# A change to a kernel

A Trainium2 kernel in Tile for eight cores. Each change is traced through the code before it is run; then its result is given, and at the end why.

## The inputs

From the reference program:

~~~python
D_MODEL = 1024
BATCH = 1
SEQ = 512
DEPTH = 2
CTX_LEN = 256
GRID_W = 64
HEAD_DIM = 64
GLA_HEADS = 4
GLA_DK = 32
GLA_DV = 64
GLA_RANK = 16
GLA_TAU = 16.0
GLA_CHUNK = 64
NAT_HEADS = 4
NAT_WIN_ROWS = 8
NAT_WIN_COLS = 16
SWA_Q_HEADS = 8
SWA_KV_HEADS = 2
SWA_WINDOW = 128
SWA_BLOCK = SWA_WINDOW
ROPE_BASE = 10000.0
N_EXPERTS = 16
EXPERT_FF = 1024
CAPACITY_FACTOR = 2
NORM_EPS = 1e-6
GLA_WIDTH = GLA_HEADS * GLA_DV
NAT_WIDTH = NAT_HEADS * HEAD_DIM
SWA_WIDTH = SWA_Q_HEADS * HEAD_DIM
MIX_WIDTH = GLA_WIDTH + NAT_WIDTH + SWA_WIDTH
KV_WIDTHS = (GLA_HEADS * GLA_DK, GLA_WIDTH, GLA_RANK, GLA_RANK, NAT_WIDTH, NAT_WIDTH, SWA_KV_HEADS * HEAD_DIM, SWA_KV_HEADS * HEAD_DIM)
Q_WIDTHS = (GLA_HEADS * GLA_DK, GLA_WIDTH, NAT_WIDTH, SWA_WIDTH)
KV_WIDTH = sum(KV_WIDTHS)
IN_WIDTH = KV_WIDTH + sum(Q_WIDTHS)
kernel_name = 'hybrid_dit_gla_natten_swa_ecmoe'
_drawn_inputs = setup_float32
def setup_float32(seed: int = 0) -> dict:
    key = jax.random.key(0)
    ks = jax.random.split(key, 18)
    def nrm(k, shape, scale):
        return jax.random.normal(k, shape, jnp.float32) * scale
    return {
        'x': nrm(ks[0], (BATCH, SEQ, D_MODEL), 1.0),
        'c': nrm(ks[1], (BATCH, D_MODEL), 1.0),
        'ctx': nrm(ks[2], (BATCH, CTX_LEN, D_MODEL), 1.0),
        'c_ctx': nrm(ks[3], (D_MODEL,), 1.0),
        'w_mod': nrm(ks[4], (DEPTH, D_MODEL, 6 * D_MODEL), 0.5 * D_MODEL ** -0.5),
        'b_mod': nrm(ks[5], (DEPTH, 6 * D_MODEL), 0.02),
        'norm_gains': 1.0 + nrm(ks[6], (DEPTH, 4, D_MODEL), 0.05),
        'w_in': nrm(ks[7], (DEPTH, D_MODEL, IN_WIDTH), D_MODEL ** -0.5),
        'w_out': nrm(ks[8], (DEPTH, MIX_WIDTH, D_MODEL), MIX_WIDTH ** -0.5),
        'gla_a_up': nrm(ks[9], (DEPTH, 2, GLA_RANK, GLA_HEADS * GLA_DK), GLA_RANK ** -0.5),
        'gla_a_bias': 1.0 + nrm(ks[10], (DEPTH, 2, GLA_HEADS * GLA_DK), 0.5),
        'gla_norm': 1.0 + nrm(ks[11], (DEPTH, GLA_DV), 0.05),
        'nat_rpb': nrm(ks[12], (DEPTH, NAT_HEADS, 2 * NAT_WIN_ROWS - 1, 2 * NAT_WIN_COLS - 1), 0.02),
        'swa_sink': nrm(ks[13], (DEPTH, SWA_Q_HEADS), 0.5),
        'w_router': nrm(ks[14], (DEPTH, D_MODEL, N_EXPERTS), D_MODEL ** -0.5),
        'w_gate': nrm(ks[15], (DEPTH, N_EXPERTS, D_MODEL, EXPERT_FF), D_MODEL ** -0.5),
        'w_up': nrm(ks[16], (DEPTH, N_EXPERTS, D_MODEL, EXPERT_FF), D_MODEL ** -0.5),
        'w_down': nrm(ks[17], (DEPTH, N_EXPERTS, EXPERT_FF, D_MODEL), EXPERT_FF ** -0.5),
    }
def setup_float32(seed=0):
    import zlib
    import numpy as np
    out = dict(_drawn_inputs(seed))
    spreads = {}
    factors = {'nat_rpb': 8.0, 'swa_sink': 8.0}
    for name, (base, spread) in spreads.items():
        noise = np.random.default_rng([zlib.crc32(name.encode()), seed]).standard_normal(out[name].shape)
        drawn = base * np.exp(spread * noise) if base else spread * noise
        out[name] = __import__('jax').numpy.asarray(drawn.astype(out[name].dtype))
    for name, factor in factors.items():
        out[name] = (out[name] * factor).astype(out[name].dtype)
    return out
def setup_inputs():
    return {k: jnp.asarray(v).astype(jnp.bfloat16) for k, v in setup_float32(0).items()}
~~~

## The kernel

This version passes the check below. Parts that the changes do not touch are left out, as marked.

~~~python
import numpy as np
import concourse.bass as bass
from concourse import mybir
F32 = mybir.dt.float32
F16 = mybir.dt.float16
BF = mybir.dt.bfloat16
ACT = mybir.ActivationFunctionType
ALU = mybir.AluOpType
AX = mybir.AxisListType
NEG = -30000.0
ALL = ("core_a", "core_b", "hbm")
GROUPS = [list(range(8))]
def input_shard_spec():
    return {
        "x": (None, ALL, None),
        "ctx": (None, ALL, None),
        "w_mod": (None, None, ALL),
        "b_mod": (None, ALL),
        "w_gate": (None, ALL, None, None),
        "w_up": (None, ALL, None, None),
        "w_down": (None, ALL, None, None),
    }
def _tables():
# ... lines 24 to 127 left out
    t["iota"] = np.tile(np.arange(64, dtype=np.float32), (128, 1))
# ... lines 129 to 142 left out
    def pack(parts, dt):
        n = sum(p.shape[-1] for p in parts)
        out = np.zeros((8, 128, n), dt)
        o = 0
        for p in parts:
            p = np.broadcast_to(p, (8,) + p.shape) if p.ndim == 2 else p
            out[:, :p.shape[1], o:o + p.shape[2]] = p
            o += p.shape[2]
        return out.reshape(1024, n)
    f32 = [("ident32", 0), ("cumf", 0), ("cumb", 0), ("rev", 0), ("slotm", 1), ("reset", 0), ("esel", 1), ("iota", 0), ("erow", 1)]
    f16 = [("gsel", 1), ("bsel", 1), ("ident16", 0), ("natsel", 1), ("rope", 1), ("swam", 1), ("glam", 0), ("rsum", 0)]
# ... lines 154 to 166 left out
    t["offs"] = offs
    return t
def kernel(tc, ins, outs):
    nc = tc.nc
    from contextlib import ExitStack
    with ExitStack() as st:
        _body(tc, nc, ins, outs, st)
def _body(tc, nc, ins, outs, st):
    V, S, PE, G = nc.vector, nc.scalar, nc.tensor, nc.gpsimd
# ... lines 176 to 184 left out
    T = _tables()
    offs = T["offs"]
    misc = px.tile([128, 512], F32, name="misc")
    turn = [0]
    def small():
        turn[0] = (turn[0] + 1) % 4
        return misc[:, 64 * turn[0]:64 * turn[0] + 64]
    def busy(n, on=None, bank=None, rows_=128, wts=None):
        for _ in range(n):
            gate(PE.matmul(misc[:] if bank is None else bank, lhsT=id16[:, 0:rows_] if wts is None else wts[:, 0:rows_], rhs=tab("swam") if wts is None else wts[:, 0:512], start=True, stop=True), on)
    def mm(shape, dt=F32, nm="mm"):
        return pm.tile(shape, dt, name=nm, tag="mm")
    def big(shape, dt=F32, nm="big"):
        return pb.tile(shape, dt, name=nm, tag="big")
    def gate(d, on):
        if on is not None:
            tc.add_manual_dep(d.ins, on.ins.name, mybir.DependencyInfo(mybir.DependencyClass.Sync, mybir.DependencyReason.DATA), reason="pace")
    gb = sp.tile([48, 2, 128], BF, name="gb")
    bb = sp.tile([7, 2, 128], BF, name="bb")
    rb = sp.tile([120, 4, 32], BF, name="rb")
# ... lines 205 to 207 left out
    cs = sp.tile([128, 2, 8], BF, name="cs")
# ... lines 209 to 211 left out
    def load_mod(l, on=None):
        wm = wp.tile([128, 8, 768], BF, name=f"wm{l}", tag="wd0")
        src = ins["w_mod"][l, :, :].rearrange("(p k) n -> p k n", p=128)
        for hh in range(0, 8, 2):
            gate(nc.sync.dma_start(out=wm[:, hh:hh + 2, :], in_=src[:, hh:hh + 2, :]), on)
        wms.append(wm)
# ... lines 218 to 222 left out
    x = sp.tile([96, 1024], F32, name="x")
    xb = sp.tile([96, 1024], BF, name="xb", tag="hx")
    tF16 = sp.tile([128, T["F16"].shape[1]], F16, name="tF16")
    tF32 = sp.tile([128, T["F32"].shape[1]], F32, name="tF32")
    tBF = sp.tile([128, T["BF"].shape[1]], BF, name="tBF")
    ts = sp.tile([24, 576], F16, name="ts")
    oh = sp.tile([128, 16, 64], F16, name="oh", tag="B8")
# ... lines 230 to 242 left out
    def tab(name, rows=128):
        o, w = offs[name]
        if name == "modsel":
            return ts[:]
        src = tF32 if name in ("ident32", "cumf", "cumb", "rev", "slotm", "reset", "esel", "iota", "erow") else tF16
        return src[0:rows, o:o + w]
    id16, id32 = tab("ident16"), tab("ident32")
    rope, swam = tab("rope", 64), tab("swam")
# ... lines 251 to 255 left out
    tiel, tiec = tBF[:, 0:560], tBF[:, 560:832]
    ones32 = sp.tile([128, 96], F32, name="ones32")
    G.memset(ones32[:], 1.0)
    eps = sp.tile([128, 1], F32, name="eps")
    V.memset(eps[:], 1e-6)
    V.tensor_copy(out=x[:], in_=xb[:])
    se = sp.tile([128, 16], F32, name="se")
    sT = sp.tile([128, 2, 8], F16, name="sT")
    csf = cs[:].rearrange("p j k -> p (j k)")
    S.activation(out=se[:], in_=csf, func=ACT.Exp, scale=-1.0)
    V.tensor_scalar(out=se[:], in0=se[:], scalar1=1.0, scalar2=None, op0=ALU.add)
    V.reciprocal(out=se[:], in_=se[:])
    V.tensor_tensor(out=sT[:].rearrange("p j k -> p (j k)"), in0=se[:], in1=csf, op=ALU.mult)
    MR = [sp.tile([24, 8, 128], F16, name=f"MR{l}") for l in range(2)]
    def make_mod(l):
        if l == 0:
            gp_, ps = mm([128, 12])[:], mm([128, 6, 2])[:]
        else:
            gp_, ps = misc[:, 256:268], misc[:, 272:284].rearrange("p (t j) -> p t j", j=2)
        PE.matmul(gp_, lhsT=gb[:, l, :], rhs=gsel, start=True, stop=True)
        mg = sp.tile([128, 12], F32, name="mg", tag="mg")
        V.tensor_copy(out=mg[:], in_=gp_)
        PE.matmul(ps.rearrange("p t j -> p (t j)"), lhsT=bb[:, l, :], rhs=bsel, start=True, stop=False)
        for k in range(8):
            for t in range(6):
                PE.matmul(ps[:, t, :], lhsT=wms[l][:, k, 128 * t:128 * t + 128], rhs=sT[:, :, k], start=False, stop=(k == 7 and t == 5))
        return ps, mg
    def share_mod(l, ps, mg):
        m32 = sp.tile([128, 12], F32, name="m32", tag="m32")
        mh = sp.tile([128, 24], F16, name="mh", tag="mh")
        V.tensor_tensor(out=m32[:], in0=ps.rearrange("p t j -> p (t j)"), in1=mg[:], op=ALU.mult)
        V.tensor_copy(out=mh[:, 0:12], in_=m32[:])
        V.tensor_tensor(out=mh[:, 12:24], in0=m32[:], in1=mh[:, 0:12], op=ALU.subtract)
        tp = mm([24, 128], F16)
        PE.transpose(tp[:], mh[:], id16)
        mrow = sp.tile([24, 128], F16, name=f"mrow{l}")
        mop = V.tensor_copy(out=mrow[:], in_=tp[:])
        with tc.collective(replica_groups=GROUPS, shared_outs=[MR[l][:]], sems=1) as cc:
            i1 = cc.remote_dma_broadcast_einops(MR[l][:], mrow[:], remote_sem=cc.sems[0], repeat="R p n -> S p R n")
            cc.wait_inc(cc.sems[0], i1, acquire=[MR[l][:]])
        return mop
    def one(shape=(128, 512)):
        return pb.tile(list(shape), F32, name="one", tag="big")
    W = {}
    def load_in(l, on=None, part=None):
        if part in (None, 0):
            W["in", l] = wp.tile([128, 8, 2336], BF, name=f"win{l}", tag="win")
        wi = W["in", l]
        src = ins["w_in"][l, :, :].rearrange("(k p) n -> p k n", p=128)
        for i, (c0, c1) in enumerate(((416, 800), (800, 1184), (0, 416), (1184, 1312), (1824, 2336), (1312, 1824))):
            if part is None or part == (0, 1, 2, 2, 2, 3)[i]:
                gate(nc.sync.dma_start(out=wi[:, :, c0:c1], in_=src[:, :, c0:c1]), on)
    def load_w(l, key, on=None, n=2):
        tg, nm, e = {"out": ("wd1", "w_out", None), "g0": ("wg0", "w_gate", 0), "u0": ("wu0", "w_up", 0), "d0": ("wd0", "w_down", 0),
                     "g1": ("win", "w_gate", 1), "u1": (None, "w_up", 1), "d1": ("wd1", "w_down", 1)}[key]
        if key == "g1":
            gu = wp.tile([128, 2, 8, 1024], BF, name=f"gu{l}", tag="win")
            W["g1", l] = gu[:, 0]
            W["u1", l] = gu[:, 1]
        elif key != "u1":
            W[key, l] = wp.tile([128, 8, 1024], BF, name=f"{key}_{l}", tag=tg)[:]
        w = W[key, l]
        src = (ins[nm][l, :, :] if e is None else ins[nm][l, e, :, :]).rearrange("(k p) n -> p k n", p=128)
        for k in range(0, 8, n):
            gate(nc.sync.dma_start(out=w[:, k:k + n, :], in_=src[:, k:k + n, :]), on)
    load_in(0, part=0)
    mrow_op = share_mod(0, *make_mod(0))
    load_in(0, mrow_op, part=1)
    nc.sync.dma_start(out=tF16[:, nE:], in_=dF16[bass.ds(spid * 128, 128), nE:])
    bias = sp.tile([128, 2, 2, 512], F16, name="bias")
    tp = mm([128, 64])
    PE.matmul(tp[:], lhsT=rb[:].rearrange("p g d -> p (g d)"), rhs=natsel, start=True, stop=True)
    rH = sp.tile([128, 2, 4, 8], F16, name="rH")
    V.tensor_copy(out=rH[:].rearrange("d h x r -> d x h r"), in_=tp[:].rearrange("d (x h r) -> d x h r", h=2, r=8))
    pss = [big([128, 2, 16, 32]) for _ in range(2)]
    for a in range(16):
        for hp in range(2):
            for b in range(4):
                PE.matmul(pss[b // 2][64 * hp:64 * hp + 64, b % 2, a, :], lhsT=oh[32 * b:32 * b + 32, a, :], rhs=rH[32 * b:32 * b + 32, hp, :, :], start=True, stop=True, tile_position=(32 * b, 64 * hp))
    bv = bias[:].rearrange("p l i (b r a) -> p b (l i) r a", b=4, r=8)
    for b in range(4):
        i_ = pss[b // 2][:, b % 2].rearrange("p a (x r) -> p x r a", r=8)
        if b % 2 == 0:
            V.tensor_copy(out=bv[:, b], in_=i_)
        else:
            S.activation(out=bv[:, b], in_=i_, func=ACT.Copy)
    qbd = sp.tile([128, 2, 2, 64], F16, name="qbd")
    G.memset(qbd[:], 0.0)
    qcbd = sp.tile([128, 2, 2, 32], F16, name="qcbd")
    G.memset(qcbd[:], 0.0)
    qsL = sp.tile([128, 2, 4, 64], F16, name="qsL")
    G.memset(qsL[:], 0.0)
    qcs = sp.tile([128, 2, 4, 32], F16, name="qcs")
    G.memset(qcs[:], 0.0)
    qb = sp.tile([128, 2, 4, 96], F32, name="qb")
    G.memset(qb[:], 0.0)
    qi = sp.tile([128, 2, 4, 96], F16, name="qi")
    G.memset(qi[:], 0.0)
    Pg = sp.tile([96, 2, 4, 96], F16, name="Pg")
    G.memset(Pg[:], 0.0)
    Wup = sp.tile([33, 2, 256], BF, name="Wup")
    G.memset(Wup[:], 0.0)
    gaT = sp.tile([33, 96], F16, name="gaT")
    G.memset(gaT[:], 1.0)
    ones = sp.tile([1, 128], F16, name="ones")
    G.memset(ones[:], 1.0)
    sinkc = sp.tile([128, 2, 4], F16, name="sinkc")
    sinkx = sp.tile([128, 2, 2], F16, name="sinkx")
    sinkr = sp.tile([1, 16], BF, name="sinkr")
    gng = sp.tile([96, 2, 64], BF, name="gng")
    wr = sp.tile([128, 2, 8, 16], BF, name="wr")
    def sink_setup():
        sps = mm([128, 2, 8])
        PE.matmul(sps[:].rearrange("p l h -> p (l h)"), lhsT=ones[:], rhs=sinkr[:], start=True, stop=True)
        for hp in range(2):
            V.tensor_copy(out=sinkc[64 * hp:64 * hp + 64], in_=sps[64 * hp:64 * hp + 64].rearrange("p l (i h) -> p l i h", h=2)[:, :, :, hp])
        for hp in range(4):
            V.tensor_copy(out=sinkx[32 * hp:32 * hp + 32], in_=sps[32 * hp:32 * hp + 32].rearrange("p l (g h) -> p l g h", h=4)[:, :, :, hp])
    def rstd_of(src, n, ncols, rows, tagp):
        r = rp.tile([rows, ncols], F32, name="rstd", tag="rstd" + tagp)
        S.activation(out=r[:], in_=src, func=ACT.Ln, scale=1.0 / n, bias=eps[0:rows, :])
        S.activation(out=r[:], in_=r[:], func=ACT.Exp, scale=-0.5)
        return r
    def sumsq(src, rows):
        junk = sp.tile([96, 1024], F16, name="junk", tag="junk")
        ss = rp.tile([96, 1], F32, name="ss", tag="ss")
        S.activation(out=junk[0:rows, :], in_=src, func=ACT.Square, accum_out=ss[0:rows, :])
        return ss
    def mod_rows(l, j, alloc=(mm, mm)):
        out = []
        for hf in range(2):
            ps = alloc[hf]([96, 512])
            for i in range(4 * hf, 4 * hf + 4):
                R_, t = divmod(8 * j + i, 6)
                last = PE.matmul(ps[:, 128 * (i - 4 * hf):128 * (i - 4 * hf) + 128], lhsT=modsel[:, t, :], rhs=MR[l][:, R_, :], start=True, stop=True)
            out.append(ps)
        return out, last
    def mods(l, ph):
        A, first = mod_rows(l, 3 * ph + 1)
        SH, _ = mod_rows(l, 3 * ph, (mm, one))
        return A, SH, first
    def mods_post(l, ph):
        GP = sp.tile([96, 1024], F16, name=f"GP{l}{ph}", tag="GP")
        ps, _ = mod_rows(l, 3 * ph + 2)
        for hf in range(2):
            S.activation(out=GP[:, 512 * hf:512 * hf + 512], in_=ps[hf][:], func=ACT.Copy)
        return GP
    HV = (slice(0, 512), slice(512, 1024))
    def rstd_bias(parts, rows, first):
        b = rp.tile([96, 1], F32, name="rb_", tag="rb_")
        V.tensor_scalar(out=b[0:rows], in0=parts[0:rows, first:first + 1], scalar1=1.0 / 1024, scalar2=1e-6, op0=ALU.mult, op1=ALU.add)
        return b
    qop = [None]
    def rstd2(parts, rows, b, second):
        q = rp.tile([96, 1], F32, name="rs_", tag="rs_")
        S.activation(out=q[0:rows], in_=parts[0:rows, second:second + 1], func=ACT.Ln, scale=1.0 / 1024, bias=b[0:rows])
        qop[0] = S.activation(out=q[0:rows], in_=q[0:rows], func=ACT.Exp, scale=-0.5)
        return q[0:rows]
    def sq_half(src, parts, hf, rows):
        junk = sp.tile([96, 512], F16, name="junk", tag="junk")
        return S.activation(out=junk[0:rows, :], in_=src, func=ACT.Square, accum_out=parts[0:rows, hf:hf + 1])
    def residual(ops, GP, rows, sw=1, out=None):
        parts = rp.tile([96, 2], F32, name="pa", tag="pa")
        t = sp.tile([96, 1024], F32, name="t", tag="t")
# ... lines 420 to 425 left out
        p2 = rp.tile([96, 2], F32, name="pa", tag="pa")
        for hf in range(2):
            d = V.scalar_tensor_tensor(out=(x if out is None else out)[0:rows, HV[hf]], in0=t[0:rows, HV[hf]], scalar=q, in1=x[0:rows, HV[hf]], op0=ALU.mult, op1=ALU.add)
        return p2, d
    def prenorm(A, SH, rows, out, parts):
        t = sp.tile([96, 1024], F32, name="t", tag="t")
        for hf in range(2):
            sq_half(x[0:rows, HV[hf]], parts, hf, rows)
            if hf == 1:
                b = rstd_bias(parts, rows, 0)
            V.tensor_tensor(out=t[0:rows, HV[hf]], in0=x[0:rows, HV[hf]], in1=A[hf][0:rows, :], op=ALU.mult)
        q = rstd2(parts, rows, b, 1)
        for hf in range(2):
            V.scalar_tensor_tensor(out=out[0:rows, HV[hf]], in0=t[0:rows, HV[hf]], scalar=q, in1=SH[hf][0:rows, :], op0=ALU.mult, op1=ALU.add)
        return q
    def make_router(l):
        at = mm([128, 2, 8, 2])
# ... lines 443 to 446 left out
        asb = sp.tile([128, 2, 8, 2], F32, name="asb", tag="asb")
        V.tensor_copy(out=asb[:], in_=at[:])
        WA = sp.tile([128, 2, 8, 2, 16], F32, name="WA", tag="WA")
        for i in range(2):
            for j in range(2):
                G.tensor_tensor(out=WA[:, i, :, j, :], in0=wr[:, l, :, :], in1=asb[:, i, :, j].unsqueeze(2).broadcast_to([128, 8, 16]), op=ALU.mult)
        return WA
    def router_cst(WA):
        cp = mm([96, 2, 16])
        for k in range(8):
            PE.matmul(cp[:], lhsT=ones32[:, 0:96], rhs=WA[:, 1, k, :, :], start=(k == 0), stop=(k == 7))
        cst = sp.tile([96, 16], F32, name="cst", tag="cst")
        V.tensor_copy(out=cst[0:64], in_=cp[0:64, 0, :])
        V.tensor_copy(out=cst[64:96], in_=cp[64:96, 1, :])
        return cst
    for l in range(2):
        two = l == 0
        rows = 96 if two else 64
        if l == 0:
# ... lines 466 to 468 left out
            for d in range(2):
                gate(nc.gpsimd.dma_start(out=Wup[16 * d:16 * d + 16, :, 128 * d:128 * d + 128], in_=ins["gla_a_up"][:, d, :, :].rearrange("l r n -> r l n")), mrow_op)
            gate(nc.gpsimd.dma_start(out=Wup[32:33, :, :], in_=ins["gla_a_bias"][:, :, :].rearrange("l d n -> l (d n)").unsqueeze(0)), mrow_op)
            gate(nc.gpsimd.dma_start(out=sinkr[:], in_=ins["swa_sink"][:, :].rearrange("l h -> (l h)").unsqueeze(0)), mrow_op)
            gate(nc.gpsimd.dma_start(out=gng[:], in_=ins["gla_norm"][:, :].unsqueeze(0).broadcast_to([96, 2, 64])), mrow_op)
        wi = W["in", l]
        h16 = sp.tile([96, 1024], F16, name="h16", tag="h16")
        if l == 0:
            parts = rp.tile([96, 2], F32, name="pa", tag="pa")
        prenorm(A, SH, 96, h16, parts)
        tp = mm([128, 8, 96], F16)
        hT = sp.tile([128, 8, 96], F16, name="hT", tag="hT")
# ... lines 481 to 488 left out
        def proj(c0, n):
            ps = mm([96, 512])
            for k in range(8):
                PE.matmul(ps[:, 0:n], lhsT=hT[:, k, :], rhs=wi[:, k, c0:c0 + n], start=(k == 0), stop=(k == 7))
            return ps
        k16 = sp.tile([96, 384], F16, name="k16", tag="k16")
        v16 = sp.tile([96, 384], F16, name="v16", tag="v16")
        q16 = sp.tile([96, 768], F16, name="q16", tag="h16")
        def do_rope(dst, ps, c0, nh):
            src = ps[0:64, c0:c0 + 64 * nh]
            tt = sp.tile([64, 2, 512], F16, name="tt", tag="t")
# ... lines 500 to 513 left out
        ps = proj(928, 256)
# ... lines 515 to 517 left out
        ps = proj(416, 512)
        V.tensor_copy(out=k16[:, 0:256], in_=ps[:, 0:256])
        S.activation(out=v16[:, 0:256], in_=ps[:, 256:512], func=ACT.Copy)
        ps = proj(0, 416)
        gk = sp.tile([96, 128], F32, name="gk", tag="gk")
        ga = sp.tile([96, 32], F32, name="ga", tag="ga")
        gv16 = sp.tile([96, 256], F16, name="gv16", tag="gv16")
        V.tensor_copy(out=gk[:], in_=ps[:, 0:128])
        V.tensor_copy(out=ga[:], in_=ps[:, 384:416])
        S.activation(out=gv16[:], in_=ps[:, 128:384], func=ACT.Copy)
        kT = sp.tile([128, 3, 96], F16, name="kT", tag="junk")
# ... lines 529 to 532 left out
        KT = sp.tile([128, 8, 288], F16, name="KT", tag="B9")
        VV = sp.tile([128, 6, 384], F16, name="VV", tag="C4")
        VL, VC = VV[:, 0:4, :], VV[:, 4:6, :]
# ... lines 536 to 549 left out
        V.tensor_copy(out=gaT[0:32, :], in_=tp[:])
# ... lines 551 to 553 left out
        la = sp.tile([96, 256], F32, name="la", tag="lA")
        lt = sp.tile([96, 256], F32, name="lt", tag="lt")
# ... lines 556 to 558 left out
        V.scalar_tensor_tensor(out=la[:], in0=zp, scalar=0.0, in1=lt[:], op0=ALU.min, op1=ALU.subtract)
        for d in range(2):
            PE.matmul(rps[:, 128 * d:128 * d + 128], lhsT=rev[:, 96 * d:96 * d + 96], rhs=la[:, 128 * d:128 * d + 128], start=True, stop=True)
        ekd = sp.tile([96, 2, 128], F32, name="ekd", tag="eg")
        S.activation(out=ekd[:].rearrange("p d k -> p (d k)"), in_=rps, func=ACT.Exp)
        kd = sp.tile([96, 2, 128], F16, name="kd", tag="kd")
        V.tensor_tensor(out=kd[:], in0=ekd[:], in1=gk[:].unsqueeze(1).broadcast_to([96, 2, 128]), op=ALU.mult)
# ... lines 566 to 569 left out
        E4 = sp.tile([128, 4, 2, 96], F32, name="E4", tag="mlo")
        e1, e2, e2p, e2m = (E4[:, i_] for i_ in range(4))
        S.activation(out=e1[:], in_=cps[:, :, 0:96], func=ACT.Exp)
        V.tensor_scalar(out=e2[:], in0=cps[:, :, 96:192], scalar1=-80.0, scalar2=80.0, op0=ALU.max, op1=ALU.min)
        S.activation(out=e2p[:], in_=e2[:], func=ACT.Exp)
        S.activation(out=e2m[:], in_=e2[:], func=ACT.Exp, scale=-1.0)
        smsg = sp.tile([128, 264], F16, name="smsg", tag="smsg")
# ... lines 577 to 580 left out
        V.tensor_copy(out=smsg[:, 0:256], in_=stp.rearrange("p s f -> p (s f)"))
        shi = smsg[:, 256:260].rearrange("p (d k) -> p d k", d=2)
        slo = smsg[:, 260:264].rearrange("p (d k) -> p d k", d=2)
        V.tensor_scalar(out=shi, in0=cps[:, :, 192:194], scalar1=NEG, scalar2=None, op0=ALU.max)
        V.scalar_tensor_tensor(out=slo, in0=cps[:, :, 192:194], scalar=NEG, in1=shi, op0=ALU.max, op1=ALU.subtract)
        GS = sp.tile([128, 8, 264], F16, name="GS", tag="B8")
# ... lines 587 to 592 left out
        ps = proj(1824, 512)
        qr = sp.tile([96, 512], F16, name="qr", tag="la")
# ... lines 595 to 600 left out
        ps = proj(1184, 128)
        gq = sp.tile([96, 128], F32, name="gq", tag="gq")
        V.tensor_scalar(out=gq[:], in0=ps[:, 0:128], scalar1=float(32 ** -0.5), scalar2=None, op0=ALU.mult)
# ... lines 604 to 611 left out
        gw = sp.tile([96, 256], F32, name="gw", tag="gw")
        pg = {}
        def p_nat():
            pg["n"] = proj(1568, 256)
        def p_natq():
            S.activation(out=q16[:, 0:256], in_=pg["n"][:, 0:256], func=ACT.Copy)
        def p_natT():
            tp = pg["t"] = mm([128, 2, 96], F16)
            for i in range(2):
                PE.transpose(tp[:, i, :], q16[:, 128 * i:128 * i + 128], id16[0:96, 0:96])
        def p_natc():
            tp = pg["t"]
            for hp in range(2):
                p_ = slice(64 * hp, 64 * hp + 64)
                V.tensor_scalar(out=qbd[p_, :, hp, :], in0=tp[p_, :, 0:64], scalar1=0.125, scalar2=None, op0=ALU.mult)
                if two:
                    V.tensor_scalar(out=qcbd[p_, :, hp, :], in0=tp[p_, :, 64:96], scalar1=0.125, scalar2=None, op0=ALU.mult)
        def p_gate(k0, k1):
            if k0 == 0:
                pg["g"] = mm([96, 512])
            for k in range(k0, k1):
                PE.matmul(pg["g"][:, 0:256], lhsT=hT[:, k, :], rhs=wi[:, k, 1312:1568], start=(k == 0), stop=(k == 7))
        def p_silu():
            ps = pg["g"]
            eg = sp.tile([96, 256], F32, name="eg", tag="eg")
            S.activation(out=eg[:], in_=ps[:, 0:256], func=ACT.Exp, scale=-1.0)
            S.activation(out=eg[:], in_=eg[:], func=ACT.Ln, bias=1.0)
            S.activation(out=eg[:], in_=eg[:], func=ACT.Exp, scale=-1.0)
            pg["e"] = eg
        def p_gw():
            V.tensor_tensor(out=gw[:], in0=pg["g"][:, 0:256], in1=pg["e"][:], op=ALU.mult)
            G.tensor_tensor(out=gw[:].rearrange("p (h d) -> p h d", h=4), in0=gw[:].rearrange("p (h d) -> p h d", h=4), in1=gng[:, l, :].unsqueeze(1).broadcast_to([96, 4, 64]), op=ALU.mult)
        kqT = sp.tile([128, 2, 96], F32, name="kqT", tag="kqT")
        ktl = sp.tile([128, 2, 96], F32, name="ktl", tag="ktl")
        gm = glam.rearrange("p (d h i) -> p d h i", d=2, h=4)
        def l_transpose():
            tp = mm([128, 2, 96])
            PE.transpose(tp[:, 0, :], gk[:], id32[0:96, 0:96])
            PE.transpose(tp[:, 1, :], gq[:], id32[0:96, 0:96])
            V.tensor_copy(out=kqT[:], in_=tp[:])
            V.tensor_tensor(out=ktl[:], in0=e2m[:], in1=kqT[:, 0:1, :].broadcast_to([128, 2, 96]), op=ALU.mult)
        def l_queries():
            for h in range(4):
                G.tensor_tensor(out=qb[32 * h:32 * h + 32, :, h, :], in0=e2p[32 * h:32 * h + 32, :, :], in1=kqT[32 * h:32 * h + 32, 1:2, :].broadcast_to([32, 2, 96]), op=ALU.mult)
            for h in range(4):
                G.tensor_tensor(out=qi[32 * h:32 * h + 32, :, h, :], in0=e1[32 * h:32 * h + 32, :, :], in1=kqT[32 * h:32 * h + 32, 1:2, :].broadcast_to([32, 2, 96]), op=ALU.mult)
        l_transpose()
        l_queries()
        WA = make_router(l)
        def l_scores(d):
            ps = mm([96, 4, 96])
            PE.matmul(ps[0:64, :, 0:64], lhsT=ktl[:, d, 0:64], rhs=qb[:, d, :, 0:64], start=True, stop=True)
            if two:
                PE.matmul(ps[64:96, :, 64:96], lhsT=ktl[:, d, 64:96], rhs=qb[:, d, :, 64:96], start=True, stop=True)
            V.tensor_tensor(out=Pg[0:64, d, :, 0:64], in0=ps[0:64, :, 0:64], in1=gm[0:64, d, :, :], op=ALU.mult)
            if two:
                V.tensor_tensor(out=Pg[64:96, d, :, 64:96], in0=ps[64:96, :, 64:96], in1=gm[64:96, d, :, 0:32], op=ALU.mult)
        mixT = sp.tile([128, 8, 96], F16, name="mixT", tag="hT")
        KTv = KT[:].rearrange("d r (i t) -> d r i t", i=3)
        def keys(i, p_, lat):
            return KTv[p_, :, i, 0:64 if lat else 96].rearrange("d r (b a) -> d b r a", a=16) if lat else KTv[p_, :, i, 64:96].rearrange("d r (b a) -> d b r a", a=16)
        every = slice(0, 128)
        tiles = [("s", 0), ("s", 1), ("s", 2), ("s", 3)] + [("cs", 0), ("cs", 1)] * two + [("n", 0), ("n", 1)] + [("cn", 0)] * two
        nt = len(tiles)
        D = [{} for _ in range(nt)]
        def t_score(j, n=0):
            kind, i = tiles[j]
            d = D[j]
            ps = d["ps"] = big([128, 1024])
            busy(n, bank=ps[:, 0:512])
            half = lambda g: slice(64 * g, 64 * g + 64)
            if kind == "s":
# ... lines 684 to 704 left out
        def t_max(j):
            d = D[j]
            d["nm"] = rp.tile([128, 1], F32, name="nm", tag="nm")
            V.tensor_reduce(out=d["nm"][:], in_=d["ps"][:, 0:d["n"]], axis=AX.X, op=ALU.max, negate=True)
        def t_exp(j):
            d = D[j]
            d["P"] = rp.tile([128, 769], F16, name="P", tag="P")
            d["sm"] = rp.tile([128, 1], F32, name="sm", tag="sm")
            S.activation(out=d["P"][:, 0:d["n"]], in_=d["ps"][:, 0:d["n"]], func=ACT.Exp, bias=d["nm"][:], scale=1.0, accum_out=d["sm"][:])
        def t_norm(j):
            d = D[j]
            sm, P = d["sm"], d["P"]
            V.reciprocal(out=sm[:], in_=sm[:])
            V.tensor_scalar(out=P[:, 0:d["nk"]], in0=P[:, 0:d["nk"]], scalar1=sm[:], scalar2=None, op0=ALU.mult)
        def t_transpose(j):
            d = D[j]
            d["tp"] = mm([128, 6, 128], F16)
            for b in range(d["nk"] // 128):
                PE.transpose(d["tp"][:, b, :], d["P"][:, 128 * b:128 * b + 128], id16)
        def t_copy(j):
            d = D[j]
            d["PT"] = rp.tile([128, 6, 128], F16, name="PT", tag="PT")
            nb = d["nk"] // 128
            S.activation(out=d["PT"][:, 0:nb].rearrange("p b q -> p (b q)"), in_=d["tp"][:, 0:nb].rearrange("p b q -> p (b q)"), func=ACT.Copy)
        def t_out(j):
# ... lines 730 to 732 left out
            PT = d["PT"]
# ... lines 734 to 745 left out
        def t_mix(j):
            kind, i = tiles[j]
            op = D[j]["op"]
            if kind in ("s", "n"):
                V.tensor_copy(out=mixT[:, (4 + i) if kind == "s" else (2 + i), 0:64], in_=op)
            else:
                t0 = 4 + 2 * i if kind == "cs" else 2
                V.tensor_copy(out=mixT[:, t0:t0 + 2, 64:96], in_=op.rearrange("p (i q) -> p i q", i=2))
        g = {}
        nk = 2 if two else 1
        def g_weights():
            S4 = sp.tile([128, 4, 8], F32, name="S4", tag="S4")
            come = V.tensor_tensor(out=S4[:], in0=GS[:, :, 256:260].rearrange("p r c -> p c r"), in1=GS[:, :, 260:264].rearrange("p r c -> p c r"), op=ALU.add)
            vv = sp.tile([128, 4, 16], F32, name="vv", tag="vv")
            sv = slotm.rearrange("p (m t s) -> p m t s", m=2, t=4)
            V.tensor_tensor(out=vv[:].rearrange("p (k d) s -> p k (d s)", k=2), in0=S4[:].rearrange("p c r -> p (c r)").unsqueeze(1).broadcast_to([128, 2, 32]), in1=sv[:, 0, :, :].rearrange("p (k d) s -> p k (d s)", k=2), op=ALU.mult)
            vi = sp.tile([128, 4, 16], F32, name="vi", tag="vi")
            V.tensor_tensor_scan(out=vi[:].rearrange("p t s -> p (t s)"), data0=reset, data1=vv[:].rearrange("p t s -> p (t s)"), initial=0.0, op0=ALU.mult, op1=ALU.add)
            wv = g["wv"] = sp.tile([128, 4, 16], F32, name="wv", tag="wv")
# ... lines 765 to 770 left out
            S.activation(out=wv[:], in_=wv[:], func=ACT.Exp)
            return come
        def g_prod(d):
            if d == 0:
                g["lat"] = sp.tile([128, 2, 16, 64], F16, name="prl", tag="t")
                if two:
                    g["ctx"] = sp.tile([128, 2, 8, 64], F16, name="prc", tag="mhi")
            for hf in range(2):
                c = 2 * d + (1 if (hf == 0) == (d == 0) else 0)
                (V if two or d == 0 else G).tensor_tensor(out=g["lat"][:, d, 8 * hf:8 * hf + 8, :], in0=GS[:, :, 64 * c:64 * c + 64], in1=g["wv"][:, d, 8 * hf:8 * hf + 8].unsqueeze(2).broadcast_to([128, 8, 64]), op=ALU.mult)
            if two:
                c = 2 * d + 1
                G.tensor_tensor(out=g["ctx"][:, d], in0=GS[:, :, 64 * c:64 * c + 64], in1=g["wv"][:, 2 + d, 8 * d:8 * d + 8].unsqueeze(2).broadcast_to([128, 8, 64]), op=ALU.mult)
        def g_comb():
            cb = g["cb"] = mm([128, 2, 2, 64])
            for s_ in range(16):
                PE.matmul(cb[:, 0], lhsT=id16, rhs=g["lat"][:, :, s_, :], start=(s_ == 0), stop=(s_ == 15))
            if two:
                for s_ in range(8):
                    PE.matmul(cb[:, 1], lhsT=id16, rhs=g["ctx"][:, :, s_, :], start=(s_ == 0), stop=(s_ == 7))
        def g_diag():
            sb = g["sb"] = sp.tile([128, 2, 2, 64], F16, name="sbd", tag="sbd")
            S.activation(out=sb[:, 0:nk], in_=g["cb"][:, 0:nk], func=ACT.Copy)
        def g_inter():
            ip = g["ip"] = mm([96, 256])
            for h in range(4):
                for k_, (r0, r1) in enumerate(((0, 64), (64, 96))[0:nk]):
                    for d in range(2):
                        PE.matmul(ip[r0:r1, 64 * h:64 * h + 64], lhsT=qi[:, d, h, r0:r1], rhs=g["sb"][:, k_, d, :], start=(d == 0), stop=False, skip_group_check=True)
                for d in range(2):
                    PE.matmul(ip[0:rows, 64 * h:64 * h + 64], lhsT=Pg[0:rows, d, h, 0:rows], rhs=gv16[0:rows, 64 * h:64 * h + 64], start=False, stop=d == 1, skip_group_check=True)
        def g_sq():
            osq = g["osq"] = sp.tile([96, 256], F32, name="osq", tag="la")
            S.activation(out=osq[0:rows], in_=g["ip"][0:rows], func=ACT.Square)
            gt = g["gt"] = sp.tile([96, 256], F32, name="gt", tag="lt")
            V.tensor_tensor(out=gt[0:rows], in0=g["ip"][0:rows], in1=gw[0:rows], op=ALU.mult)
            oss = g["oss"] = sp.tile([96, 4], F32, name="oss", tag="oss")
            V.tensor_reduce(out=oss[0:rows], in_=osq[0:rows].rearrange("p (h d) -> p h d", h=4), axis=AX.X, op=ALU.add)
            g["r"] = rstd_of(oss[0:rows, :], 64, 4, rows, "g")
        def g_norm():
            gmix = g["gmix"] = sp.tile([96, 256], F16, name="gmix", tag="gmix")
            V.tensor_tensor(out=gmix[0:rows].rearrange("p (h d) -> p h d", h=4), in0=g["gt"][0:rows].rearrange("p (h d) -> p h d", h=4), in1=g["r"][:].unsqueeze(2).broadcast_to([rows, 4, 64]), op=ALU.mult)
        def g_mixT():
            tp = mm([128, 2, 96], F16)
            for i in range(2):
                PE.transpose(tp[:, i, 0:rows], g["gmix"][0:rows, 128 * i:128 * i + 128], id16[0:rows, 0:rows])
            V.tensor_copy(out=mixT[:, 0:2, 0:rows], in_=tp[:, :, 0:rows])
        yo = {}
        def w_out(k, first=False, last=False):
            for hf in range(2):
                PE.matmul(yo["p"][hf][0:rows, :], lhsT=mixT[:, k, 0:rows], rhs=W["out", l][:, k, 512 * hf:512 * hf + 512], start=first, stop=last)
        g0 = 3
        ET = mybir.EngineType
        with tc.manual_schedule(engines={ET.PE, ET.Activation, ET.DVE}):
            for it in range(nt + 3):
                if it < nt:
                    t_score(it, 2 if it >= nt - 3 else 0)
                elif it == nt:
                    yo["p"] = [one([96, 512])]
                    busy(4, bank=yo["p"][0][:], rows_=96)
                elif it == nt + 1:
                    yo["p"].append(one([96, 512]))
                    busy(2, bank=yo["p"][0][:], rows_=96)
                if it == 0:
                    p_nat()
# ... lines 836 to 865 left out
                if it == nt + 1:
                    GP = mods_post(l, 0)
# ... lines 868 to 892 left out
                    g_inter()
                    g_sq()
                elif it == g0 + 5:
                    g_norm()
            g_mixT()
            for k in (2, 3, 0, 1):
                w_out(k, last=(k == 1))
        yp = yo["p"]
        parts, _ = residual(yp, GP, rows)
        A, SH, _ = mods(l, 1)
        if two:
            mod1 = make_mod(1)
        hx = sp.tile([96, 1024], F16, name="hx", tag="hx")
        tpb = big([128, 8, 128])
        xT = sp.tile([128, 8, 96], F32, name="xT", tag="mhi")
        for k in range(8):
            PE.transpose(tpb[:, k, 0:rows], x[0:rows, 128 * k:128 * k + 128], id32[0:rows, 0:rows])
        q = prenorm(A, SH, rows, hx, parts)
        for hf in range(2):
            S.activation(out=xT[:, 4 * hf:4 * hf + 4, 0:rows], in_=tpb[:, 4 * hf:4 * hf + 4, 0:rows], func=ACT.Copy)
        lq = mm([96, 2, 16])
        for k in range(8):
            PE.matmul(lq[0:rows, 0:rows // 32 - 1, :], lhsT=xT[:, k, 0:rows], rhs=WA[:, 0, k, 0:rows // 32 - 1, :], start=(k == 0), stop=(k == 7))
        lp = sp.tile([96, 16], F32, name="lp", tag="lp")
        for j, (r0, r1) in enumerate(((0, 64), (64, 96))[0:2 if two else 1]):
            V.scalar_tensor_tensor(out=lp[r0:r1], in0=lq[r0:r1, j, :], scalar=q[r0:r1], in1=cst[r0:r1], op0=ALU.mult, op1=ALU.add)
        nm = rp.tile([96, 1], F32, name="nmr", tag="nmr")
        sm = rp.tile([96, 1], F32, name="smr", tag="smr")
        aff = sp.tile([96, 16], F32, name="aff", tag="aff")
        V.tensor_reduce(out=nm[0:rows], in_=lp[0:rows, :], axis=AX.X, op=ALU.max, negate=True)
        ai = S.activation(out=aff[0:rows], in_=lp[0:rows, :], func=ACT.Exp, bias=nm[0:rows], scale=1.0, accum_out=sm[0:rows])
        with tc.issue_after(ai.ins):
            S.preload_act_table_set("silu_and_others")
        V.reciprocal(out=sm[0:rows], in_=sm[0:rows])
        V.tensor_scalar(out=aff[0:rows], in0=aff[0:rows], scalar1=sm[0:rows], scalar2=None, op0=ALU.mult)
        tp = mm([16, 96])
        PE.transpose(tp[:, 0:rows], aff[0:rows, :], id32[0:rows, 0:rows])
        affT = sp.tile([16, rows], F32, name=f"affT{l}", tag="affT")
        V.tensor_copy(out=affT[:], in_=tp[:, 0:rows])
        AT = sp.tile([16, 8, rows], F32, name=f"AT{l}", tag="mlo")
        HL = sp.tile([128, 4, 1024], F16, name="HL", tag="B9")
        HC = sp.tile([128, 2, 1024], F16, name="HC", tag="C4")
        nbt = 6 if two else 4
        AC = sp.tile([128, nbt, 16], F32, name=f"AC{l}", tag="AC")
        so = [AT[:], AC[:], HL[:]] + ([HC[:]] if two else [])
        with tc.collective(replica_groups=GROUPS, shared_outs=so, sems=4) as cc:
            i1 = cc.remote_dma_broadcast_einops(AT[:], affT[:], remote_sem=cc.sems[0], repeat="R e t -> S e R t")
            i4 = cc.remote_dma_broadcast_einops(AC[:, 0:4, :], aff[0:64, :], remote_sem=cc.sems[3], repeat="R (b a) f -> S (R a) b f", sizes={"a": 16})
            if two:
                i4 += cc.remote_dma_broadcast_einops(AC[:, 4:6, :], aff[64:96, :], remote_sem=cc.sems[3], repeat="R (b a) f -> S (R a) b f", sizes={"a": 16})
            i2 = cc.remote_dma_broadcast_einops(HL[:], hx[0:64, :], remote_sem=cc.sems[1], repeat="R (b a) f -> S (R a) b f", sizes={"a": 16})
            if two:
                i3 = cc.remote_dma_broadcast_einops(HC[:], hx[64:96, :], remote_sem=cc.sems[2], repeat="R (b a) f -> S (R a) b f", sizes={"a": 16})
            cc.wait_inc(cc.sems[0], i1, acquire=[AT[:]])
            cc.wait_inc(cc.sems[3], i4, acquire=[AC[:]])
            cc.wait_inc(cc.sems[1], i2, acquire=[HL[:]])
            if two:
                cc.wait_inc(cc.sems[2], i3, acquire=[HC[:]])
        groups = [(0, 4, 64, 512, tiel)] + ([(1, 2, 32, 256, tiec)] if two else [])
        Sel = {}
        ns = 96 if two else 64
        am = sp.tile([128, nbt, 2, 16], F32, name=f"am{l}", tag="am")
        acolt = sp.tile([128, nbt, 2], F32, name=f"acol{l}", tag="acol")
        a16t = sp.tile([128, nbt, 2], F16, name=f"a16{l}", tag="a16")
        V.tensor_tensor(out=am[:], in0=AC[:].unsqueeze(2).broadcast_to([128, nbt, 2, 16]), in1=erow.rearrange("p (e f) -> p e f", e=2).unsqueeze(1).broadcast_to([128, nbt, 2, 16]), op=ALU.mult)
        got = V.tensor_reduce(out=acolt[:], in_=am[:], axis=AX.X, op=ALU.add)
# ... lines 959 to 963 left out
        for kind, nb, cap, ntok, tie in groups:
            b0 = 0 if kind == 0 else 4
            acol, a16 = acolt[:, b0:b0 + nb, :], a16t[:, b0:b0 + nb, :]
            rank = sp.tile([128, 2, 4], F32, name="rank", tag=f"rank{kind}")
            sel = sp.tile([128, 2, 4, cap], F16, name="sel", tag=["la", "kd"][kind])
            Sel[kind] = (acol, a16, rank, sel)
        rowps = {}
        def rows_of(e):
            for kind, nb, cap, ntok, tie in groups:
                t0, tpc = (64, 32) if kind else (0, 64)
                rowp = rowps[e, kind] = mm([128, 512]) if e == 1 else one()
                PE.matmul(rowp[:, 0:ntok], lhsT=esel[:, e:e + 1].broadcast_to([16, 128]), rhs=AT[:, :, t0:t0 + tpc], start=True, stop=True)
        def select(e):
            for kind, nb, cap, ntok, tie in groups:
                t0 = 0 if kind == 0 else 64
                tpc = 64 if kind == 0 else 32
                acol, a16, rank, sel = Sel[kind]
                pad = 16 * (nb - 1)
                rowp = rowps[e, kind]
                for b in range(nb):
                    junk = rp.tile([128, 512], F16, name="jk", tag="P")
                    V.scalar_tensor_tensor(out=junk[:, 0:ntok], in0=rowp[:, 0:ntok], scalar=acol[:, b, e:e + 1], in1=tie[:, pad - 16 * b:pad - 16 * b + ntok], op0=ALU.subtract, op1=ALU.is_gt, accum_out=rank[:, e, b:b + 1])
                for b in range(nb):
                    (G if e == 1 and kind == 0 else V).tensor_scalar(out=sel[:, e, b, :], in0=iota[:, 0:cap], scalar1=rank[:, e, b:b + 1], scalar2=None, op0=ALU.is_equal)
        sgA = sp.tile([128, 512], F16, name="sgA", tag="eg")
        sgB = sp.tile([96, 256], F16, name="sgB", tag="gq")
        gcA = sp.tile([128, 1], F32, name="gcA", tag="gcA")
        gcB = sp.tile([96, 1], F32, name="gcB", tag="gcB")
        ysA = sp.tile([128, 1024], F16, name="ysA", tag="ysb")
        ysB = sp.tile([96, 1024], F16, name="ysB", tag="h16")
        if not two:
            yT = sp.tile([128, 8, 2, 64], F16, name="yT", tag="t")
# ... lines 996 to 998 left out
        def place(e, kind):
            return (64 * e, 64, sgA, gcA, ysA) if kind == 0 else (64 - 64 * e, 32, sgB, gcB, ysB)
        def gather(e):
            xsT = sp.tile([128, 8, ns], F16, name=f"xsT{l}{e}", tag=["mhi", "hT"][e])
            first = None
            for kp in range(2):
                xp = mm([128, 4, ns])
                for kk in range(4):
                    k = 4 * kp + kk
                    for kind, nb, cap, ntok, tie in groups:
                        H = HL if kind == 0 else HC
                        r0 = 64 * kind
                        for b in range(nb):
                            m_ = PE.matmul(xp[:, kk, r0:r0 + cap], lhsT=H[:, b, 128 * k:128 * k + 128], rhs=Sel[kind][3][:, e, b, :], start=(b == 0), stop=(b == nb - 1))
                            first = m_
                o_, i_ = xsT[:, 4 * kp:4 * kp + 4].rearrange("p k s -> p (k s)"), xp[:].rearrange("p k s -> p (k s)")
                S.activation(out=o_, in_=i_, func=ACT.Copy)
            return xsT, first
        def slots(e):
            for kind, nb, cap, ntok, tie in groups:
                r0, n, sg_, gc, ys = place(e, kind)
                gp = mm([128, 1])
                tp = mm([128, 512], F16)
                acol, a16, rank, sel = Sel[kind]
                for b in range(nb):
                    PE.matmul(gp[r0:r0 + cap, :], lhsT=sel[:, e, b, :], rhs=a16[:, b, e:e + 1], start=(b == 0), stop=(b == nb - 1))
                for b in range(nb):
                    PE.transpose(tp[r0:r0 + cap, 128 * b:128 * b + 128], sel[:, e, b, :], id16)
                V.tensor_copy(out=gc[r0:r0 + cap, :], in_=gp[r0:r0 + cap, :])
                V.tensor_copy(out=sg_[r0:r0 + cap, 0:128 * nb], in_=tp[r0:r0 + cap, 0:128 * nb])
        def expert(e, xsT, mid):
            pad = two and e == 1
            M = 128 if pad else ns
            m0 = 0 if two or e == 0 else 64
            hid = (sp if e == 1 else rp).tile([128, 8, M], F16, name=f"hid{l}{e}", tag="junk" if e == 1 else "P")
            if pad:
                G.memset(hid[:, :, 32:64], 0.0)
            for fg in range(2):
                gp = mm([128, 4, ns])
                up = mm([128, 4, ns])
                for pt, key in ((gp, "g"), (up, "u")):
                    w = W[f"{key}{e}", l]
                    for f in range(4):
                        ft = 4 * fg + f
                        for k in range(8):
                            PE.matmul(pt[:, f, :], lhsT=w[:, k, 128 * ft:128 * ft + 128], rhs=xsT[:, k, :], start=(k == 0), stop=(k == 7))
                sg = rp.tile([128, 4, ns], F32, name=f"sg{l}", tag="PT")
                last = S.activation(out=sg[:], in_=gp[:], func=ACT.Silu)
                f0 = 4 * fg
                if pad:
                    V.tensor_tensor(out=hid[:, f0:f0 + 4, 64:128], in0=sg[:, :, 0:64], in1=up[:, :, 0:64], op=ALU.mult)
                    V.tensor_tensor(out=hid[:, f0:f0 + 4, 0:32], in0=sg[:, :, 64:96], in1=up[:, :, 64:96], op=ALU.mult)
                else:
                    V.tensor_tensor(out=hid[:, f0:f0 + 4, :], in0=sg[:], in1=up[:], op=ALU.mult)
            mid()
            if not two:
                dT = [one([128, 4, 64]), one([128, 4, 64])]
                w = W[f"d{e}", l]
                for dt in range(8):
                    for k in range(8):
                        PE.matmul(dT[dt // 4][:, dt % 4, :], lhsT=w[:, k, 128 * dt:128 * dt + 128], rhs=hid[:, k, :], start=(k == 0), stop=(k == 7))
                S.activation(out=yT[:, 0:4, e, :], in_=dT[0][:], func=ACT.Copy)
                V.tensor_copy(out=yT[:, 4:8, e, :], in_=dT[1][:])
                if e == 0:
                    for hf in range(2):
                        tp = mm([128, 4, 128], F16)
                        for i in range(4):
                            PE.transpose(tp[:, i, :], yT[:, 4 * hf + i].rearrange("p e s -> p (e s)"), id16)
                        o_, i_ = ysA[:, 512 * hf:512 * hf + 512], tp[:].rearrange("p i s -> p (i s)")
                        if hf == 0:
                            S.activation(out=o_, in_=i_, func=ACT.Copy, scale=gcA[:])
                        else:
                            V.tensor_scalar(out=o_, in0=i_, scalar1=gcA[:], scalar2=None, op0=ALU.mult)
                return last
            dp = [one(), one()]
            w = W[f"d{e}", l]
            for hf in range(2):
                for k in range(8):
                    PE.matmul(dp[hf][m0:m0 + M, :], lhsT=hid[:, k, :], rhs=w[:, k, 512 * hf:512 * hf + 512], start=(k == 0), stop=(k == 7))
            for hf in range(2):
                for kind, nb, cap, ntok, tie in groups[::-1]:
                    r0, n, sg_, gc, ys = place(e, kind)
                    o_, i_ = ys[r0:r0 + n, 512 * hf:512 * hf + 512], dp[hf][r0:r0 + n, :]
                    if hf == 0:
                        S.activation(out=o_, in_=i_, func=ACT.Copy, scale=gc[r0:r0 + n, :])
                    else:
                        V.tensor_scalar(out=o_, in0=i_, scalar1=gc[r0:r0 + n, :], scalar2=None, op0=ALU.mult)
            return last
        rows_of(1)
        rows_of(0)
        select(1)
        xs1, first = gather(1)
        if two:
            share_mod(1, *mod1)
        select(0)
        expert(1, xs1, lambda: slots(1))
        xs0, _ = gather(0)
        if two:
            load_in(1)
        last = expert(0, xs0, lambda: slots(0))
        with tc.issue_after(last.ins):
            S.preload_act_table_set("natural_log_exp_and_others")
        YL = sp.tile([128, 4, 1024], F16, name="YL", tag="B8")
        YC = sp.tile([128, 2, 1024], F16, name="YC", tag="t")
        RL = sp.tile([128, 4, 1024], F16, name="RL", tag="B9")
        RC = sp.tile([128, 2, 1024], F16, name="RC", tag="C4")
        pieces = [(1, b) for b in range(2)] * two + [(0, b) for b in range(4)]
        kinds = (1, 0) if two else (0,)
        so = [RL[:]] + ([RC[:]] if two else [])
        j = 0
        for hf in range(2):
            for kind, b in pieces:
                Y, sg_, ys = (YC, sgB, ysB) if kind else (YL, sgA, ysA)
                sc = mm([128, 512]) if hf == 0 or j % 2 else one()
                PE.matmul(sc[:], lhsT=sg_[:, 128 * b:128 * b + 128], rhs=ys[:, HV[hf]], start=True, stop=True)
                onact = j not in (4, 6, 8, 10) if two else j % 2 == 0
                j += 1
                if onact:
                    S.activation(out=Y[:, b, HV[hf]], in_=sc[:], func=ACT.Copy)
                else:
                    V.tensor_copy(out=Y[:, b, HV[hf]], in_=sc[:])
        with tc.collective(replica_groups=GROUPS, shared_outs=so, sems=2 * len(kinds)) as cc:
            inc = [0] * 4
            for hf in range(2):
                for kind, b in pieces:
                    Y, R_ = (YC, RC) if kind else (YL, RL)
# ... lines 1125 to 1130 left out
        GP = mods_post(l, 1)
        yp = [one([96, 512]), one([96, 512])]
        busy(8)
        rsl = rsum[:, 0:256].rearrange("p (b t) -> p b t", b=4)
        rsc = rsum[:, 256:320].rearrange("p (b t) -> p b t", b=2)
# ... lines 1136 to 1141 left out
        if l == 1:
            xo = sp.tile([64, 1024], BF, name="xo", tag="h16")
        parts, upd = residual(yp, GP, rows, 0, None if two else xo)
        if two:
            load_w(1, "out", upd)
            A, SH, _ = mods(1, 0)
    XO = sp.tile([128, 2, 4, 512], BF, name="XO", tag="B8")
# ... lines 1149 to 1157 left out
~~~

## The check

Each version is built for the chip and then run in the instruction-level simulator with its race detector on. The run must end, and the outputs must be finite and agree with the reference within bounds. A version can fail by a data race, a semaphore race, a deadlock, NaN or inf, wrong values, a read of memory that it has not written, or a refusal by the build. The simulator fills memory that was never written with NaN and refuses most reads of bytes that still belong to an earlier tile. Tile gives a tile its slot at its first write; tiles of one tag take their slots in the order in which the code first writes them, while other ready work may be reordered; a deadlock over slots is found when the kernel is built.

## Change 1, to the kernel above

~~~diff
--- before.py
+++ after.py
@@ -916,6 +916,7 @@
         lp = sp.tile([96, 16], F32, name="lp", tag="lp")
         for j, (r0, r1) in enumerate(((0, 64), (64, 96))[0:2 if two else 1]):
             V.scalar_tensor_tensor(out=lp[r0:r1], in0=lq[r0:r1, j, :], scalar=q[r0:r1], in1=cst[r0:r1], op0=ALU.mult, op1=ALU.add)
+        busy(4)
         nm = rp.tile([96, 1], F32, name="nmr", tag="nmr")
         sm = rp.tile([96, 1], F32, name="smr", tag="smr")
         aff = sp.tile([96, 16], F32, name="aff", tag="aff")
@@ -929,6 +930,7 @@
         PE.transpose(tp[:, 0:rows], aff[0:rows, :], id32[0:rows, 0:rows])
         affT = sp.tile([16, rows], F32, name=f"affT{l}", tag="affT")
         V.tensor_copy(out=affT[:], in_=tp[:, 0:rows])
+        busy(6)
         AT = sp.tile([16, 8, rows], F32, name=f"AT{l}", tag="mlo")
         HL = sp.tile([128, 4, 1024], F16, name="HL", tag="B9")
         HC = sp.tile([128, 2, 1024], F16, name="HC", tag="C4")
~~~

### Trace

1. The diff.
   - Hunk 1: `busy(4)` after the `lp` loop. Four matmuls into `misc[:]`, operands `id16[:, 0:128]` and `tab("swam")`, in both layers.
   - Hunk 2: `busy(6)` after the `affT` copy. Six more into the same tile. No semaphore, tag or SBUF tile is new.

2. Legality. `misc` is [128, 512] F32, 2048 bytes per partition, one bank. `id16[:, 0:128]` gives 128 output rows, and `tab("swam")` gives 128 input rows. The operands are F16 in SBUF and the output is F32 in PSUM. `tF16` is fully loaded in layer 0 before this point (`dF16` with `nE:`, the first part by unprinted lines). The existing `busy(8)` has the same operands. Nothing here is illegal, and the space is unchanged.

3. Is anything live in `misc` at these places? With l == 1, `make_mod` takes `gp_, ps = misc[:, 256:268], misc[:, 272:284]...`. It is called as `mod1 = make_mod(1)` in the layer 0 trip, after `mods(l, 1)`. `gp_` is copied at once into `mg` in SBUF. `ps` is not copied: 12 columns stay in PSUM and the view is returned.

4. Where is `ps` read? In `share_mod(1, *mod1)`, after `gather(1)`: `V.tensor_tensor(out=m32[:], in0=ps..., in1=mg[:], op=ALU.mult)`. The layer 0 order is thus `make_mod(1)`, `busy(4)`, `busy(6)`, `rows_of`, `select(1)`, `gather(1)`, `share_mod(1)`. Both new calls fall between the write and the read.

5. What do they do to the 12 columns? First trip of `busy(4)`: `start=True`, output columns 0 to 511, so 272..283 are replaced by id.T @ swam, that is `swam[:, 272:284]`. The second to fourth trips, and all six of `busy(6)`, write the same again. The Trainium skill's PSUM page states that a first_mm matmul overwrites the elements it writes, so nothing of the modulation sum survives.

6. Could this be a race instead? Tile tracks dependencies on `misc`: the new matmuls follow those of `make_mod` on the same engine, and the DVE read depends on the last writer. The accesses are ordered and the loss is the same on every schedule. The bytes were written, so it is not a read of unwritten memory. No slot is requested, so no new slot cycle arises.

7. In layer 1 `make_mod` is not called, so there `busy` overwrites nothing later read from these columns.

8. What values arrive? `_tables` and `t_score` are left out. Printed: `t_max` and `t_exp` read scores straight from PSUM, and `t_norm` only scales, so the window mask must already be additive in the scores. `swam` has 512 columns in F16, and `NEG = -30000.0` is the only printed mask-sized constant; the exact entry stays unseen.

9. Key order by `keys` is (b, r, a), column 128b + 16r + a. Columns 272..283 are b = 2, r = 1, a = 0..11: tokens 64 + 32 + 0..11 = 96..107. Cores 4 to 7 hold tokens 256 upward, at least 149 away, beyond `SWA_WINDOW = 128`. Their `ps` would be the mask constant on all partitions; cores 0 and 1 would give 0.

10. Through `share_mod`: -30000 times a gain near 1 fits F16 in `mh`. `MR[1]` then carries it from R = 4..7. In layer 1 phase 1, A uses chunks 32..39: 32 = 6·5 + 2, 39 = 6·6 + 3, so R is 5 and 6. SH uses chunks 24..31, R 4 and 5.

11. Phase 0 of layer 1: A uses chunks 8..15 (R 1, 2) and SH uses 0..7 (R 0, 1). Core 2 is at most 95 tokens away, so these are probably zeros, with a finite but wrong first half.

12. Phase 1 `prenorm`: t = x·A in F32, then `out=hx` in F16 receives t·q + SH, about -30000·(xq) - 30000. For normalised x above about 1.2 the magnitude exceeds 65504, so an F16 cast gives inf. `hx` is broadcast into `HL`, and `gather` multiplies it by one-hot `sel`: 0·inf is NaN. Whether the cast saturates instead, the Trainium skill does not say; in that case the values are finite and wrong.

13. Weighing. The overwrite of the second layer's modulation in `misc[:, 272:284]` is certain on every schedule. No build refusal, race or deadlock precedes it. With a mask constant of the size printed, overflow to inf in `hx` is expected before any comparison of outputs; plain wrong values are the alternative if the mask is mild or the cast saturates. The forecast is inf or NaN.

Verdict before the run: it produces NaN or inf (chance of passing: 3 in 100).

### Result

The version produced NaN or inf.

~~~text
concourse.bass_interp.WorkerFailure: Worker process crashed during simulation: 1 (exit code 1), 4 (exit code 1), 6 (exit code 1), 8 (exit code 1)
Worker 1 raised bass_rust.NonfiniteError: hx_2647 has 7683 nonfinite elements, 11.72332763671875%
(The other workers' errors are in this exception's `raised`, and on stderr.)
~~~

## Trying a fix

Steps 4, 5 and 12 found it: `busy` overwrites the unread `ps` in `misc[:, 272:284]`. Worker 1's 7683 nonfinite elements at 11.72% imply 65536, the 64 by 1024 part of `hx` that layer 1 writes. The repair reads `ps` before the first `busy(4)`.

~~~diff
--- before.py
+++ after.py
@@ -280,9 +280,9 @@
             for t in range(6):
                 PE.matmul(ps[:, t, :], lhsT=wms[l][:, k, 128 * t:128 * t + 128], rhs=sT[:, :, k], start=False, stop=(k == 7 and t == 5))
-        return ps, mg
-    def share_mod(l, ps, mg):
         m32 = sp.tile([128, 12], F32, name="m32", tag="m32")
+        V.tensor_tensor(out=m32[:], in0=ps.rearrange("p t j -> p (t j)"), in1=mg[:], op=ALU.mult)
+        return m32
+    def share_mod(l, m32):
         mh = sp.tile([128, 24], F16, name="mh", tag="mh")
-        V.tensor_tensor(out=m32[:], in0=ps.rearrange("p t j -> p (t j)"), in1=mg[:], op=ALU.mult)
         V.tensor_copy(out=mh[:, 0:12], in_=m32[:])
         V.tensor_tensor(out=mh[:, 12:24], in0=m32[:], in1=mh[:, 0:12], op=ALU.subtract)
@@ -320,5 +320,5 @@
             gate(nc.sync.dma_start(out=w[:, k:k + n, :], in_=src[:, k:k + n, :]), on)
     load_in(0, part=0)
-    mrow_op = share_mod(0, *make_mod(0))
+    mrow_op = share_mod(0, make_mod(0))
     load_in(0, mrow_op, part=1)
     nc.sync.dma_start(out=tF16[:, nE:], in_=dF16[bass.ds(spid * 128, 128), nE:])
@@ -1092,5 +1092,5 @@
         xs1, first = gather(1)
         if two:
-            share_mod(1, *mod1)
+            share_mod(1, mod1)
         select(0)
         expert(1, xs1, lambda: slots(1))
~~~

The multiply now reads `ps` inside `make_mod`, so the first `busy(4)` must wait for that read and the product survives in `m32`. No tile, byte of space or semaphore is added; `m32` is only held longer, and its layer 0 use is over. The remaining risk is an unprinted user of `misc` that is still live at either new `busy`. The existing `busy(8)` and the consumed `small()` slices make this unlikely. Chance of passing: 91 in 100.

The patched version passed the check.

The run confirms that, with `m32` computed in `make_mod`, both new `busy` calls pass the check; the patched version was not run on a chip. The patch cures the fault and keeps all ten matmuls; the multiply now comes before them, and `m32` is held longer. Each hunk was not tested alone. The forecast's claim that the `small()` slices are consumed rests partly on left-out lines.

## Why change 1 failed

The deciding rule is on the Trainium skill's PSUM page: a matmul that opens a group overwrites the elements it writes. Before the change no printed line wrote these columns between `make_mod(1)` and `share_mod(1, *mod1)`: `small()` stays in columns 0 to 255, and the unbanked `busy(8)` comes after `share_mod`.

On a chip the modulation would be lost in the same way, since the overwrite follows from the code and the PSUM rule.

The trace in hindsight. Steps 3 to 5 decided it, and they hold: the uncopied `ps`, its late read, and ten full-bank overwrites between them. Recounted, the column range and the chunk-to-R arithmetic of steps 10 and 11 hold too.

Steps 8 to 12 rested on left-out table lines. The size and sign of the mask, and step 9's "the mask constant on all partitions", were guesses. The share of nonfinite elements fits them without proving them.

The result settles step 12's open doubt: `hx` itself became nonfinite, so the NaN through `gather` was not needed to stop the run. The patched version's pass fits a fault confined to the late read of `ps`.

To carry over. When adding filler matmuls that write a shared PSUM tile, list every view of that tile that they overlap and that is still unread at that point, including views that a helper returns and a later call reads.
